# A change to a kernel

A Trainium2 kernel in Tile for eight cores. Each change is traced through the code before it is run; then its result is given, and at the end why.

## The inputs

From the reference program:

~~~python
D_MODEL = 1024
BATCH = 1
SEQ = 1024
DEPTH = 2
GRID_W = 64
CTX_LEN = 256
N_MIXERS = 4
EPS = 1e-6
ROPE_THETA = 10000.0
Q_BLOCK = 128
FNET_GROUPS = 8
FNET_GROUP_DIM = D_MODEL // FNET_GROUPS
DIFF_HEAD_DIM = 64
DIFF_HEADS = D_MODEL // (2 * DIFF_HEAD_DIM)
HGRN_EXPAND = 128
HGRN_HEADS = D_MODEL // HGRN_EXPAND
HGRN_HEAD_V = D_MODEL // HGRN_HEADS
HGRN_FORGET_DIM = HGRN_HEADS * HGRN_EXPAND
HGRN_CHUNK = 64
GQA_HEAD_DIM = 128
GQA_Q_HEADS = D_MODEL // GQA_HEAD_DIM
GQA_KV_HEADS = 2
GQA_GROUP = GQA_Q_HEADS // GQA_KV_HEADS
D_FF = -(-8 * D_MODEL // (3 * 256)) * 256
N_FNET_LAYERS = len(range(0, DEPTH, N_MIXERS))
N_DIFF_LAYERS = len(range(1, DEPTH, N_MIXERS))
N_HGRN_LAYERS = len(range(2, DEPTH, N_MIXERS))
N_GQA_LAYERS = len(range(3, DEPTH, N_MIXERS))
kernel_name = 'hybrid_interleaved_dit_trunk'
_drawn_inputs = setup_float32
def setup_float32(seed: int = 0) -> dict:
    key = jax.random.key(0)
    ks = iter(jax.random.split(key, 32))
    D = D_MODEL
    def nrm(shape, scale):
        return jax.random.normal(next(ks), shape, jnp.float32) * scale
    def gain(shape):
        return 1.0 + nrm(shape, 0.05)
    return {
        'x': nrm((BATCH, SEQ, D), 1.0),
        'c': nrm((BATCH, D), 1.0),
        'ctx': nrm((BATCH, CTX_LEN, D), 1.0),
        'c_ctx': nrm((D,), 1.0),
        'w_ada': nrm((DEPTH, D, 6 * D), 0.5 * D ** -0.5),
        'b_ada': nrm((DEPTH, 6 * D), 0.02),
        'norm_gain': gain((DEPTH, 2, D)),
        'ffn_w_in': nrm((DEPTH, D, 2 * D_FF), D ** -0.5),
        'ffn_w_out': nrm((DEPTH, D_FF, D), D_FF ** -0.5),
        'fnet_w_out': nrm((N_FNET_LAYERS, D, D), D ** -0.5),
        'fnet_b_out': nrm((N_FNET_LAYERS, D), 0.02),
        'diff_w_in': nrm((N_DIFF_LAYERS, D, 3 * D), D ** -0.5),
        'diff_q_gain': gain((N_DIFF_LAYERS, 2, DIFF_HEAD_DIM)),
        'diff_k_gain': gain((N_DIFF_LAYERS, 2, DIFF_HEAD_DIM)),
        'diff_lambda': nrm((N_DIFF_LAYERS, 4, DIFF_HEAD_DIM), 0.1),
        'diff_subln_gain': gain((N_DIFF_LAYERS, 2 * DIFF_HEAD_DIM)),
        'diff_w_out': nrm((N_DIFF_LAYERS, D, D), D ** -0.5),
        'hgrn_w_in': nrm((N_HGRN_LAYERS, D, 5 * D), D ** -0.5),
        'hgrn_lower_bound': nrm((2, DEPTH, HGRN_FORGET_DIM), 1.0),
        'hgrn_norm_gain': gain((N_HGRN_LAYERS, HGRN_HEAD_V)),
        'hgrn_w_out': nrm((N_HGRN_LAYERS, D, D), D ** -0.5),
        'gqa_w_in': nrm((N_GQA_LAYERS, D, (GQA_Q_HEADS + 2 * GQA_KV_HEADS) * GQA_HEAD_DIM), D ** -0.5),
        'gqa_q_gain': gain((N_GQA_LAYERS, GQA_HEAD_DIM)),
        'gqa_k_gain': gain((N_GQA_LAYERS, GQA_HEAD_DIM)),
        'gqa_w_out': nrm((N_GQA_LAYERS, D, D), D ** -0.5),
    }
def setup_float32(seed=0):
    import zlib
    import numpy as np
    out = dict(_drawn_inputs(seed))
    spreads = {}
    factors = {'fnet_b_out': 8.0,
     'diff_q_gain': 8.0,
     'diff_k_gain': 8.0,
     'diff_lambda': 4.231,
     'diff_subln_gain': 5.649}
    for name, (base, spread) in spreads.items():
        noise = np.random.default_rng([zlib.crc32(name.encode()), seed]).standard_normal(out[name].shape)
        drawn = base * np.exp(spread * noise) if base else spread * noise
        out[name] = __import__('jax').numpy.asarray(drawn.astype(out[name].dtype))
    for name, factor in factors.items():
        out[name] = (out[name] * factor).astype(out[name].dtype)
    return out
def setup_inputs():
    return {k: jnp.asarray(v).astype(jnp.bfloat16) for k, v in setup_float32(0).items()}
~~~

## The kernel

This version passes the check below.

~~~python
import math
from contextlib import ExitStack
import numpy as np
import concourse.bass as bass
from concourse import mybir
BF = mybir.dt.bfloat16
F16 = mybir.dt.float16
F32 = mybir.dt.float32
ACTF = mybir.ActivationFunctionType
ALU = mybir.AluOpType
AX = mybir.AxisListType
GROUPS = [list(range(8))]
WARM = (10, 8, 8, 6, 0)
D = 1024
FF = 2816
EPS = 1e-6
LAM_INIT = 0.8 - 0.6 * math.exp(-0.3)
CORES = ("core_a", "core_b", "hbm")
TD = mybir.DependencyInfo(mybir.DependencyClass.Sync, mybir.DependencyReason.DATA)
def input_shard_spec():
    return {}
def _dft_tables():
    n = np.arange(512)[:, None]
    r = np.arange(256)[None]
    ae = 2 * np.pi * ((n * 2 * r) % 1024) / 1024
    ao = 2 * np.pi * ((n * (2 * r + 1)) % 1024) / 1024
    ce, se, co, so = np.cos(ae), np.sin(ae), np.cos(ao), np.sin(ao)
    se[:, 0] = np.where(np.arange(512) % 2 == 0, 1.0, -1.0)
    t = np.concatenate([ce, se, co, so], 1).reshape(4, 128, 1024).transpose(1, 0, 2)
    return np.ascontiguousarray(t.reshape(128, -1)).astype(np.float16)
def _const16():
    c = np.arange(128)
    a = 2 * np.pi * ((c[:, None] * c[None]) % 128) / 128
    perm = np.zeros((128, 128))
    perm[c, (c // 64) * 64 + (c % 64 + 32) % 64] = 1.0
    blk = (c[:, None] // 64 == c[None] // 64).astype(float)
    sel = np.zeros((128, 256))
    sel[c, 96 + c // 4] = 1.0
    t = np.stack([np.cos(a), np.sin(a), -np.sin(a), np.eye(128), perm, blk, sel[:, :128], sel[:, 128:]], 1)
    return np.ascontiguousarray(t.reshape(128, -1)).astype(np.float16)
def _rope_tables():
    tok = np.arange(1024).reshape(8, 2, 64).transpose(1, 0, 2).reshape(-1)
    f = 10000.0 ** (-np.arange(16) / 16.0)
    ang = np.concatenate([(tok // 64)[:, None] * f, (tok % 64)[:, None] * f], 1)
    cos, sin = np.cos(ang), np.sin(ang)
    d = np.arange(128) % 64
    C = cos[:, d % 32].T
    S = sin[:, d % 32].T * np.where(d < 32, -1.0, 1.0)[:, None]
    return np.concatenate([C, S], 1).astype(np.float16)
def kernel(tc, ins, outs):
    nc = tc.nc
    pid = nc.partition_id()
    V, S, PE, GP = nc.vector, nc.scalar, nc.tensor, nc.gpsimd
    dft_d = nc.inline_tensor(_dft_tables(), name="dft_tab")
    c16_d = nc.inline_tensor(_const16(), name="c16_tab")
    rope_d = nc.inline_tensor(_rope_tables(), name="rope_tab")
    es = ExitStack()
    with es:
        es.enter_context(tc.manual_schedule())
        P = es.enter_context(tc.tile_pool(name="persist", bufs=1))
        ring = es.enter_context(tc.tile_pool(name="ring", bufs=8))
        oring = es.enter_context(tc.tile_pool(name="oring", bufs=11))
        big = []
        hold = [None]
        def wdma(out, in_, lag=3):
            d = nc.sync.dma_start(out=out, in_=in_)
            if len(big) >= lag:
                tc.add_manual_dep(d.ins, big[-lag].ins.name, TD, reason="queue depth")
            if hold[0] is not None:
                tc.add_manual_dep(d.ins, hold[0].ins.name, TD, reason="exchange first")
            big.append(d)
            return d
        def rtile(shape, dt=BF):
            return ring.tile(shape, dt, name="rw", tag="rw")
        def load_cols(src, c0, n, dyn=False, lag=3, mid=None):
            w = rtile([128, 8, n])
            s = src.rearrange("(k p) f -> p k f", p=128)
            for h in range(2):
                if h == 1 and mid is not None:
                    mid()
                wdma(w[:, 4 * h:4 * h + 4, :], s[:, 4 * h:4 * h + 4, bass.ds(c0, n) if dyn else slice(c0, c0 + n)], lag)
            return w
        def a2a(dst, src, pat):
            with tc.collective(replica_groups=GROUPS, shared_outs=[dst], sems=1) as cc:
                (recv,) = cc.sems
                inc = cc.remote_dma_broadcast_einops(dst, src, remote_sem=recv, rearrange=pat)
                cc.wait_inc(recv, inc, acquire=[dst])
        def ag(dst, src, pat="R p f -> S p R f"):
            with tc.collective(replica_groups=GROUPS, shared_outs=[dst], sems=1) as cc:
                (recv,) = cc.sems
                inc = cc.remote_dma_broadcast_einops(dst, src, remote_sem=recv, repeat=pat)
                cc.wait_inc(recv, inc, acquire=[dst])
        WK = es.enter_context(tc.tile_pool(name="work", bufs=1))
        XO = es.enter_context(ExitStack())
        xown = XO.enter_context(tc.tile_pool(name="xo", bufs=1)).tile([128, D], BF, name="xown")
        nc.sync.dma_start(out=xown[:], in_=ins["x"][0][bass.ds(pid * 128, 128), :])
        cstat = XO.enter_context(tc.tile_pool(name="xc", bufs=1)).tile([128, 256], BF, name="cstat")
        nc.sync.dma_start(out=cstat[:], in_=ins["ctx"][0][bass.ds(pid * 32, 32), :].rearrange("t (q c) -> (t q) c", q=4))
        rows = P.tile([71, 128], BF, name="rows")
        def row(r0, n, src):
            nc.sync.dma_start(out=rows[r0:r0 + n, :], in_=src)
        c16 = P.tile([128, 8, 128], F16, name="c16")
        Cc, Sc, nSc, ident, perm, blk = (c16[:, i, :] for i in range(6))
        eps = P.tile([128, 1], F32, name="eps")
        V.memset(eps[:], EPS)
        identb = P.tile([128, 128], BF, name="identb")
        onesb = P.tile([128, 128], BF, name="onesb")
        V.memset(onesb[:], 1.0)
        blkb = P.tile([128, 128], BF, name="blkb")
        ones = P.tile([128, 128], F16, name="ones")
        V.memset(ones[:], 1.0)
        dmy = P.tile([128, 1], F32, name="dmy")
        def preload(func):
            S.activation(dmy[:], eps[:], func)
        vecs = P.tile([128, 71], F32, name="vecs")
        mods = [P.tile([128, 48, 2], F32, name=f"mods{i}") for i in range(2)]
        xT = P.tile([128, 8, 160], F32, name="xT")
        cond = P.tile([128, 8, 2], F16, name="cond")
        HALF = ((0, 64), (64, 160))
        psF = es.enter_context(ExitStack())
        PSB = [psF.enter_context(tc.psum_pool(name="psF", bufs=1)), 5]
        def mm():
            return PSB[0].tile([128, 512], F32, name="mm", tag="mm" if len(PSB) == 2 else "st", bufs=PSB[1])
        def tpt(dt):
            return PSB[0].tile([128, 2048 // mybir.dt.size(dt)], dt, name="tp", tag="tp", bufs=2)
        def sst():
            return PSB[0].tile([128, 512], F32, name="ssp", tag="ssp", bufs=1)
        def ada(i, w, t0, n, r0):
            ps = mm()
            for t in range(n):
                for k in range(8):
                    PE.matmul(ps[:, 2 * t:2 * t + 2], w[:, k, t * 128:(t + 1) * 128], cond[:, k, :], start=k == 0, stop=k == 7)
            own = P.tile([128, n, 2], F32, name=f"modown{i}{t0}")
            V.tensor_tensor(own[:], ps[:, 0:2 * n].rearrange("p (t w) -> p t w", w=2),
                            vecs[:, r0:r0 + n].unsqueeze(2).broadcast_to([128, n, 2]), op=ALU.add)
            return mods[i][:, t0:t0 + 8 * n, :].rearrange("p (r t) w -> p r (t w)", r=8), own[:].rearrange("p t w -> p (t w)")
        def scale_of(i, j):
            a = P.tile([128, 8, 2], F32, name=f"a{i}{j}")
            sc = mods[i][:, (3 * j + 1) * 8:(3 * j + 2) * 8, :]
            g = vecs[:, 16 + (2 * i + j) * 8:24 + (2 * i + j) * 8].unsqueeze(2).broadcast_to([128, 8, 2])
            V.scalar_tensor_tensor(a[:], sc, 1.0, g, op0=ALU.add, op1=ALU.mult)
            return a
        def shift_of(i, j):
            return mods[i][:, 3 * j * 8:(3 * j + 1) * 8, :]
        def gate_of(i, j):
            return mods[i][:, (3 * j + 2) * 8:(3 * j + 3) * 8, :]
        def warm(n):
            if n:
                ps = mm()
                for _ in range(n):
                    PE.matmul(ps[:], ident, c16[:, 0:4, :].rearrange("p a b -> p (a b)"), start=True, stop=True)
        class Stat:
            def __init__(self, n):
                self.n, self.ps, self.pend = n, sst(), []
            def push(self, m, xap, nm=1):
                sq = WK.tile([128, 512], BF, name="sq", tag="sq", bufs=4)
                S.activation(sq[:, 0:nm * self.n].rearrange("p (m t) -> p m t", m=nm), xap, ACTF.Square)
                self.pend += [(m + i, sq[:, i * self.n:(i + 1) * self.n]) for i in range(nm)]
            def flush(self, keep=0):
                while len(self.pend) > keep:
                    m, sq = self.pend.pop(0)
                    PE.matmul(self.ps[:, 0:self.n], onesb[:], sq, start=m == 0, stop=m == 7)
            def rstd(self):
                self.flush()
                rs = WK.tile([128, 128], F32, name="nrs", tag="nrs", bufs=2)
                S.activation(rs[:, 0:self.n], self.ps[:, 0:self.n], ACTF.Abs_reciprocal_sqrt, bias=eps[:], scale=1.0 / D)
                return rs
        def premod(xsrc, n, a, g0=0, g1=8, eng=None, xa=None):
            if xa is None:
                xa = WK.tile([128, 8, 96], F32, name="xa", tag="xa", bufs=2)
            eng = eng or V
            eng.tensor_tensor(xa[:, g0:g1, 0:64], xsrc[:, g0:g1, 0:64], a[:, g0:g1, 0:1].broadcast_to([128, g1 - g0, 64]), op=ALU.mult)
            if n > 64:
                eng.tensor_tensor(xa[:, g0:g1, 64:n], xsrc[:, g0:g1, 64:n], a[:, g0:g1, 1:2].broadcast_to([128, g1 - g0, n - 64]), op=ALU.mult)
            return xa
        def modulate(dst, xa, rs, n, sh):
            for h in range(2):
                ms = slice(4 * h, 4 * h + 4)
                end = V.tensor_tensor((dst if sh is None else xa)[:, ms, 0:n], xa[:, ms, 0:n], rs[:, 0:n].unsqueeze(1).broadcast_to([128, 4, n]), op=ALU.mult)
                if sh is None:
                    continue
                V.tensor_tensor(dst[:, ms, 0:64], xa[:, ms, 0:64], sh[:, ms, 0:1].broadcast_to([128, 4, 64]), op=ALU.add)
                if n > 64:
                    V.tensor_tensor(dst[:, ms, 64:n], xa[:, ms, 64:n], sh[:, ms, 1:2].broadcast_to([128, 4, n - 64]), op=ALU.add)
            return end
        def residual(m, hf, ps, gate):
            x = xT[:, m, HALF[hf][0]:HALF[hf][1]]
            V.scalar_tensor_tensor(x[:, 0:64], ps[:, 0:64], gate[:, m, 0:1], x[:, 0:64], op0=ALU.mult, op1=ALU.add)
            if hf == 1:
                V.scalar_tensor_tensor(x[:, 64:96], ps[:, 64:96], gate[:, m, 1:2], x[:, 64:96], op0=ALU.mult, op1=ALU.add)
        hT = P.tile([128, 8, 160], F16, name="hT")
        with tc.tile_pool(name="fnet", bufs=1) as FP:
            xcol = FP.tile([128, 8, 128], BF, name="xcol")
            wdma(xcol[:], ins["x"][0].rearrange("(t p) c -> p t c", p=128)[:, :, bass.ds(pid * 128, 128)], 2)
            nc.sync.dma_start(out=c16[:].rearrange("p a b -> p (a b)"), in_=c16_d[:])
            tab = FP.tile([128, 4, 2, 512], F16, name="tab")
            for q in range(2):
                wdma(tab[:, 2 * q:2 * q + 2].rearrange("p a b c -> p (a b c)"), dft_d[:, q * 2048:(q + 1) * 2048], 2)
            row(0, 8, ins["c"].rearrange("a (k p) -> (a k) p", p=128))
            row(8, 8, ins["c_ctx"].rearrange("(k p) -> k p", p=128))
            row(68, 2, ins["b_ada"][0].rearrange("(t p) -> t p", p=128)[bass.ds(pid, 9), :][::8, :])
            row(70, 1, ins["norm_gain"][0, 0].rearrange("(t p) -> t p", p=128)[bass.ds(pid, 1), :])
            ctxc = FP.tile([128, 2, 128], BF, name="ctxc")
            nc.sync.dma_start(out=ctxc[:], in_=ins["ctx"][0].rearrange("(t p) c -> p t c", p=128)[:, :, bass.ds(pid * 128, 128)])
            wown = FP.tile([128, 8, 2, 128], BF, name="wown")
            wsrc = ins["w_ada"][0].rearrange("(k p) f -> p k f", p=128)
            for j in range(2):
                wdma(wown[:, :, j, :], wsrc[:, :, bass.ds(j * D + pid * 128, 128)])
            ctxown = FP.tile([32, D], BF, name="ctxown")
            rowsb = FP.tile([64, 128], BF, name="rowsb")
            brow = ins["b_ada"].rearrange("i (t p) -> i t p", p=128)
            def small():
                nc.sync.dma_start(out=ctxown[:], in_=ins["ctx"][0][bass.ds(pid * 32, 32), :])
                nc.sync.dma_start(out=rowsb[0:32, :], in_=ins["norm_gain"].rearrange("i j (k p) -> (i j k) p", p=128))
                nc.sync.dma_start(out=rowsb[32:40, :], in_=ins["fnet_b_out"].rearrange("a (k p) -> (a k) p", p=128))
                nc.sync.dma_start(out=rowsb[40:44, :], in_=brow[0][bass.ds(pid * 4 + 16, 4), :])
                nc.sync.dma_start(out=rowsb[44:46, :], in_=brow[1][bass.ds(pid * 2, 2), :])
                nc.sync.dma_start(out=rowsb[46:50, :], in_=brow[1][bass.ds(pid * 4 + 16, 4), :])
            wada0 = load_cols(ins["w_ada"][0], 2 * D + pid * 512, 512, True, mid=small)
            wf = [load_cols(ins["fnet_w_out"][0], 0, 512)]
            u = FP.tile([128, 2, 514], F16, name="u")
            v = FP.tile([128, 2, 514], F16, name="v")
            GP.memset(v[:], 0.0)
            junk = FP.tile([128, D], BF, name="junk")
            ssx = FP.tile([128, 2], F32, name="ssx")
            S.activation(junk[:], xown[:], ACTF.Square, accum_out=ssx[:, 0:1])
            S.activation(junk[:, 0:256], cstat[:], ACTF.Square, accum_out=ssx[:, 1:2])
            preload(ACTF.Abs_reciprocal_sqrt)
            ssall = FP.tile([128, 8, 2], F32, name="ssall")
            ag(ssall[:], ssx[:])
            V.tensor_copy(identb[:], ident)
            sel = FP.tile([128, 224], BF, name="sel")
            V.tensor_copy(sel[:], c16[:, 6:8, :].rearrange("p a b -> p (a b)")[:, 0:224])
            rst = FP.tile([128, 10], F32, name="rst")
            S.activation(rst[:, 0:8], ssall[:, :, 0], ACTF.Abs_reciprocal_sqrt, bias=eps[:], scale=1.0 / D)
            hl = FP.tile([128, 2, 8], BF, name="hl")
            V.tensor_copy(hl[:, 0, :], ssall[:, :, 1])
            V.tensor_tensor(hl[:, 1, :], ssall[:, :, 1], hl[:, 0, :], op=ALU.subtract)
            warm(4)
            cps = sst()
            for j in range(4):
                PE.matmul(cps[:, 0:4].rearrange("p (h t) -> p h t", h=2), sel[:, 96 - 32 * j:224 - 32 * j], hl[:, :, j::4], start=j == 0, stop=j == 3)
            warm(WARM[0] - 6)
            xp = tpt(BF)
            for m in range(8):
                PE.transpose(xp[:, m * 128:(m + 1) * 128], xown[:, m * 128:(m + 1) * 128], identb[:])
            xn = FP.tile([128, 10, 128], F16, name="xn")
            xs = FP.tile([128, 4, 128], F16, name="xs")
            xd = FP.tile([128, 4, 128], F16, name="xd")
            for t in range(4):
                S.activation(xn[:, 4 + t, :], xcol[:, 4 + t, :], ACTF.Copy, scale=rst[:, 4 + t:5 + t])
                V.tensor_scalar(xn[:, t, :], xcol[:, t, :], rst[:, t:t + 1], None, op0=ALU.mult)
            V.tensor_tensor(xs[:], xn[:, 0:4, :], xn[:, 4:8, :], op=ALU.add)
            V.tensor_tensor(xd[:], xn[:, 0:4, :], xn[:, 4:8, :], op=ALU.subtract)
            ch = FP.tile([128, 4], F32, name="ch")
            V.tensor_copy(ch[:], cps[:, 0:4])
            V.tensor_tensor(ch[:, 0:2], ch[:, 0:2], ch[:, 2:4], op=ALU.add)
            S.activation(rst[:, 8:10], ch[:, 0:2], ACTF.Abs_reciprocal_sqrt, bias=eps[:], scale=1.0 / D)
            vp = tpt(BF)
            PE.transpose(vp[:, 0:71], rows[:], identb[0:71, 0:71])
            V.tensor_copy(vecs[:, 0:16], vp[:, 0:16])
            V.tensor_copy(vecs[:, 68:71], vp[:, 68:71])
            preload(ACTF.Silu)
            S.activation(cond[:].rearrange("p k w -> p w k"), vecs[:, 0:16].rearrange("p (w k) -> p w k", w=2), ACTF.Silu)
            S.copy(xT[:, :, 0:128], xp[:].rearrange("p (m t) -> p m t", m=8))
            for t in range(2):
                V.tensor_scalar(xn[:, 8 + t, :], ctxc[:, t, :], rst[:, 8 + t:9 + t], None, op0=ALU.mult)
            pre = FP.tile([128, 3], F32, name="pre")
            V.tensor_scalar(pre[:, 0:1], vecs[:, 69:70], 1.0, None, op0=ALU.add)
            for w, n in ((0, 1024), (1, 256)):
                V.tensor_scalar(pre[:, 1 + w:2 + w], vecs[:, 70:71], 1.0 / math.sqrt(n * 128.0), None, op0=ALU.mult)
            pe_, po_, pc = mm(), mm(), mm()
            for t in range(4):
                PE.matmul(pe_[:], xs[:, t, :], tab[:, t, 0, :], start=t == 0, stop=t == 3)
            for t in range(4):
                PE.matmul(po_[:], xd[:, t, :], tab[:, t, 1, :], start=t == 0, stop=t == 3)
            pown = sst()
            for j in range(2):
                for k in range(8):
                    PE.matmul(pown[:, 2 * j:2 * j + 2], wown[:, k, j, :], cond[:, k, :], start=k == 0, stop=k == 7)
            osh = FP.tile([128, 2], F32, name="osh")
            osc = FP.tile([128, 2], F32, name="osc")
            for w, n in ((0, 1024), (1, 256)):
                V.tensor_scalar(osc[:, w:w + 1], pown[:, 2 + w:3 + w], pre[:, 0:1], pre[:, 1 + w:2 + w], op0=ALU.add, op1=ALU.mult)
                V.tensor_scalar(osh[:, w:w + 1], pown[:, w:w + 1], vecs[:, 68:69], n / math.sqrt(n * 128.0), op0=ALU.add, op1=ALU.mult)
            for t in range(2):
                PE.matmul(pc[:, 0:256], xn[:, 8 + t, :], tab[:, t, 0, ::2], start=t == 0, stop=t == 1)
            for w, n in ((0, 1024), (1, 256)):
                h = n // 2
                sc = osc[:, w:w + 1]
                if w == 0:
                    V.tensor_scalar(u[:, 0, 0:512:2], pe_[:, 0:256], sc, None, op0=ALU.mult)
                    V.tensor_scalar(u[:, 0, 1:512:2], po_[:, 0:256], sc, None, op0=ALU.mult)
                    S.activation(v[:, 0, 2:512:2], pe_[:, 257:512], ACTF.Copy, scale=sc)
                    S.activation(v[:, 0, 1:512:2], po_[:, 256:512], ACTF.Copy, scale=sc)
                    vz = pe_[:, 256:257]
                else:
                    V.tensor_scalar(u[:, 1, 0:h], pc[:, 0:h], sc, None, op0=ALU.mult)
                    S.activation(v[:, 1, 1:h], pc[:, h + 1:2 * h], ACTF.Copy, scale=sc)
                    vz = pc[:, h:h + 1]
                V.tensor_scalar(u[:, w, 0:1], u[:, w, 0:1], osh[:, w:w + 1], None, op0=ALU.add)
                V.tensor_scalar(u[:, w, h:h + 1], vz, sc, None, op0=ALU.mult)
            yA = FP.tile([128, 8, 160], F16, name="yA")
            for w, h in ((0, 512), (1, 128)):
                lo, hi = mm(), mm()
                PE.matmul(lo[:, 0:h], Cc, u[:, w, 0:h], start=True, stop=False)
                PE.matmul(lo[:, 0:h], nSc, v[:, w, 0:h], start=False, stop=True)
                PE.matmul(hi[:, 0:h], Cc, u[:, w, 1:h + 1], start=True, stop=False)
                PE.matmul(hi[:, 0:h], Sc, v[:, w, 1:h + 1], start=False, stop=True)
                a, b = (0, 128) if w == 0 else (128, 160)
                V.tensor_copy(yA[:, 0:4, a:b], lo[:, 0:h].rearrange("p (s t) -> p s t", s=4))
                yw = S.copy(yA[:, 4:8, a:b], hi[:, 0:h][:, ::-1].rearrange("p (s t) -> p s t", s=4))
            vpb = tpt(BF)
            PE.transpose(vpb[:, 0:50], rowsb[0:50, :], identb[0:50, 0:50])
            V.tensor_copy(vecs[:, 16:66], vpb[:, 0:50])
            md, mo = ada(0, wada0, 16, 4, 56)
            warm(WARM[1])
            preload(ACTF.Abs_reciprocal_sqrt)
            V.tensor_copy(blkb[:], blk)
            xp2 = tpt(BF)
            for m in range(8):
                PE.transpose(xp2[:, m * 32:(m + 1) * 32], ctxown[:, m * 128:(m + 1) * 128], identb[0:32, 0:32])
            S.copy(xT[:, :, 128:160], xp2[:, 0:256].rearrange("p (m t) -> p m t", m=8))
            yT = FP.tile([128, 8, 160], F16, name="yT")
            hold[0] = yw
            wf.append(load_cols(ins["fnet_w_out"][0], 512, 512))
            with tc.collective(replica_groups=GROUPS, shared_outs=[md, yT[:]], sems=2) as cc:
                i1 = cc.remote_dma_broadcast_einops(yT[:], yA[:], remote_sem=cc.sems[1], rearrange="R p S f -> S p R f")
                i0 = cc.remote_dma_broadcast_einops(md, mo, remote_sem=cc.sems[0], repeat="R p f -> S p R f")
                cc.wait_inc(cc.sems[0], i0, acquire=[md])
                cc.wait_inc(cc.sems[1], i1, acquire=[yT[:]])
            gb = FP.tile([128, 8, 2], F32, name="gb")
            g01 = gate_of(0, 0)
            V.tensor_tensor(gb[:], g01, vecs[:, 48:56].unsqueeze(2).broadcast_to([128, 8, 2]), op=ALU.mult)
            def add_bias(a, b, w):
                V.tensor_tensor(xT[:, :, a:b], xT[:, :, a:b], gb[:, :, w:w + 1].broadcast_to([128, 8, b - a]), op=ALU.add)
            add_bias(0, 64, 0)
            a02, sh02 = scale_of(0, 1), shift_of(0, 1)
            def wf_half(hf, ms, st):
                a, b = HALF[hf]
                for m in ms:
                    ps = mm()
                    for k in range(8):
                        PE.matmul(ps[:, 0:b - a], wf[m // 4][:, k, (m % 4) * 128:(m % 4 + 1) * 128], yT[:, k, a:b], start=k == 0, stop=k == 7)
                    residual(m, hf, ps, g01)
                    st.push(m, xT[:, m:m + 1, a:b])
                    st.flush(3)
            st = None
            for hf, (a, b) in enumerate(HALF):
                st = Stat(b - a)
                wf_half(hf, range(8), st)
                if hf == 0:
                    add_bias(64, 128, 0)
                    add_bias(128, 160, 1)
                xa = premod(xT[:, :, a:b], b - a, a02)
                rs = st.rstd()
                modulate(hT[:, :, a:b], xa, rs, b - a, sh02)
            preload(ACTF.Silu)
        XO.close()
        psF.close()
        actT = P.tile([128, 22, 160], BF, name="actT")
        def load_in(i, c):
            w = rtile([128, 8, 2, 256])
            wi = ins["ffn_w_in"][i].rearrange("(k p) f -> p k f", p=128)
            for a in range(2):
                wdma(w[:, :, a, :], wi[:, :, a * FF + c * 256:a * FF + (c + 1) * 256])
            return w
        def load_out(i, c):
            w = oring.tile([128, 2, 1024], BF, name="ow", tag="ow")
            wdma(w[:], ins["ffn_w_out"][i].rearrange("(j p) d -> p j d", p=128)[:, 2 * c:2 * c + 2, :])
            return w
        def up_mm(w, h, a, b):
            n = b - a
            pg, pu_ = mm(), mm()
            for ps, g in ((pg, 0), (pu_, 1)):
                for j in range(2):
                    for k in range(8):
                        PE.matmul(ps[:, j * n:(j + 1) * n], w[:, k, g, j * 128:(j + 1) * 128], h[:, k, a:b], start=k == 0, stop=k == 7)
            return pg, pu_
        def up_act(c, pgu, a, b):
            n = b - a
            sl = WK.tile([128, 320], F32, name="sl", tag="sl", bufs=2)
            S.activation(sl[:, 0:2 * n], pgu[0][:, 0:2 * n], ACTF.Silu)
            V.tensor_tensor(actT[:, 2 * c:2 * c + 2, a:b], sl[:, 0:2 * n].rearrange("p (j t) -> p j t", j=2),
                            pgu[1][:, 0:2 * n].rearrange("p (j t) -> p j t", j=2), op=ALU.mult)
        def up(c, w, h, a, b):
            up_act(c, up_mm(w, h, a, b), a, b)
        QP = es.enter_context(ExitStack())
        Q = QP.enter_context(tc.tile_pool(name="qkv", bufs=1, reuse_waits="tile"))
        rope = Q.tile([128, 2, 1024], F16, name="rope")
        rows2 = Q.tile([3, 128], BF, name="rows2")
        lamb = Q.tile([128, 4, 64], BF, name="lamb")
        vec2 = P.tile([128, 3], F32, name="vec2")
        nlam = P.tile([128, 1], F32, name="nlam")
        kz = [P.tile([128, 1280], F16, name=f"kz{c}") for c in range(2)]
        qz = [P.tile([128, 1024], F16, name=f"qz{c}") for c in range(2)]
        va = P.tile([128, 10, 130], BF, name="va")
        for c in range(2):
            oth = slice(64 - 64 * c, 128 - 64 * c)
            GP.memset(kz[c][oth], 1.0)
        GP.memset(va[:, :, 128:129], 1.0)
        mz = [P.tile([128, 128], F16, name=f"mz{i}") for i in range(3)]
        for m_ in mz:
            GP.memset(m_[:], 0.0)
        psG = es.enter_context(ExitStack())
        PSB[1] = 4
        PSB[0] = psG.enter_context(tc.psum_pool(name="psG", bufs=1, reuse_waits="tile"))
        accA = PSB[0].tile([128, 8, 64], F32, name="accA", tag="accA")
        accB = [PSB[0].tile([128, n, 96], F32, name=f"accB{n}", tag=f"accB{n}") for n in (5, 3)]
        def acc(m, hf):
            if hf == 0:
                return accA[:, m, :]
            return accB[0][:, m, :] if m < 5 else accB[1][:, m - 5, :]
        def out_mm(ow, j, m, hf):
            a, b = HALF[hf]
            PE.matmul(acc(m, hf), ow[j // 2][:, j % 2, m * 128:(m + 1) * 128], actT[:, j, a:b], start=False, stop=j == 21 and (m == 7 or (m == 4 and hf == 1)))
        zw = P.tile([128, 128], BF, name="zw")
        GP.memset(zw[:], 0.0)
        zx = P.tile([128, 512], BF, name="zx")
        GP.memset(zx[:], 0.0)
        for a_, n in ((accB[0], 480), (accB[1], 288), (accA, 512)):
            PE.matmul(a_[:].rearrange("p a t -> p (a t)"), zw[:], zx[:, 0:n], start=True, stop=False)
        def out_all(j, hfs=(0, 1)):
            for m in range(8):
                for hf in hfs:
                    out_mm(ow, j, m, hf)
        SPLIT = 9
        win0, ow = [], []
        for c in range(11):
            win0.append(load_in(0, c))
            ow.append(load_out(0, c))
            if c == 7:
                wada1 = load_cols(ins["w_ada"][1], pid * 256, 256, True)
        for i, nm in enumerate(("diff_q_gain", "diff_k_gain")):
            nc.sync.dma_start(out=rows2[i:i + 1, :], in_=ins[nm].rearrange("a c d -> a (c d)"))
        nc.sync.dma_start(out=rows2[2:3, :], in_=ins["diff_subln_gain"][:, :])
        nc.sync.dma_start(out=lamb[:], in_=ins["diff_lambda"].rearrange("a j d -> a (j d)").broadcast_to([128, 256]).rearrange("p (j d) -> p j d", j=4))
        wqkv = rtile([128, 8, 3, 128])
        wsrc = ins["diff_w_in"][0].rearrange("(k p) (s f) -> p k s f", p=128, s=3)
        for i in (1, 0, 2):
            wdma(wqkv[:, :, i, :], wsrc[:, :, i, bass.ds(pid * 128, 128)])
        nc.sync.dma_start(out=rope[:].rearrange("p a b -> p (a b)"), in_=rope_d[:])
        for hf in range(2):
            for c in range(2):
                up(c, win0[c], hT, *HALF[hf])
        for c in range(2, SPLIT):
            up(c, win0[c], hT, 0, 160)
            for j in (2 * c - 4, 2 * c - 3):
                out_all(j)
        g02 = gate_of(0, 1)
        HP = es.enter_context(ExitStack())
        H = HP.enter_context(tc.tile_pool(name="hall", bufs=1, reuse_waits="tile"))
        hh = [H.tile([128, 8, 64], F16, name="hA"), H.tile([128, 8, 96], F16, name="hB")]
        hall = [H.tile([128, 8, 8, 64], F16, name="hallA"), H.tile([128, 8, 8, 96], F16, name="hallB")]
        def out_pe(hf):
            for g0, g1 in (((0, 5), (5, 8)) if hf == 1 else ((0, 8),)):
                for m in range(g0, g1):
                    for j in range(20, 22):
                        out_mm(ow, j, m, hf)
        def out_gate(hf, g0, g1):
            n = g1 - g0
            src = accA[:] if hf == 0 else accB[0 if g0 == 0 else 1][:]
            which = "B" if n == 5 else "A"
            w = HALF[hf][1] - HALF[hf][0]
            tmp = WK.tile([128, 480 if n == 5 else 512], F32, name="rtmp" + which, tag="rtmp" + which, bufs=1)[:, 0:n * w].rearrange("p (m t) -> p m t", m=n)
            V.tensor_tensor(tmp[:, 0:n, 0:64], src[:, :, 0:64], g02[:, g0:g1, 0:1].broadcast_to([128, n, 64]), op=ALU.mult)
            if hf == 1:
                V.tensor_tensor(tmp[:, 0:n, 64:96], src[:, :, 64:96], g02[:, g0:g1, 1:2].broadcast_to([128, n, 32]), op=ALU.mult)
            return tmp
        def out_add(hf, st, g0, g1, tmp):
            a, b = HALF[hf]
            for e0, e1 in (((0, 4), (4, 8)) if hf == 0 else ((g0, g1),)):
                V.tensor_tensor(xT[:, e0:e1, a:b], xT[:, e0:e1, a:b], tmp[:, e0 - g0:e1 - g0, 0:b - a], op=ALU.add)
                st.push(e0, xT[:, e0:e1, a:b], e1 - e0)
                xas[hf] = premod(xT[:, :, a:b], b - a, a11, e0, e1, GP if e0 == 0 else V, xas[hf])
        xas = [None, None]
        ag(*ada(1, wada1, 0, 2, 60))
        a11, sh11 = scale_of(1, 0), shift_of(1, 0)
        up(9, win0[9], hT, *HALF[0])
        for j in (14, 15):
            out_all(j)
        up(9, win0[9], hT, *HALF[1])
        for j in (16, 17):
            out_all(j)
        for hf in range(2):
            up(10, win0[10], hT, *HALF[hf])
        preload(ACTF.Abs_reciprocal_sqrt)
        for j in (18, 19):
            out_all(j, (0,))
        out_pe(0)
        for j in (18, 19):
            out_all(j, (1,))
        out_pe(1)
        sh16 = Q.tile([128, 8, 2], F16, name="sh16")
        V.tensor_copy(sh16[:], sh11)
        sts = [Stat(64), Stat.__new__(Stat)]
        sts[1].n, sts[1].pend = 96, []
        out_add(0, sts[0], 0, 8, out_gate(0, 0, 8))
        rs = sts[0].rstd()
        tmp = out_gate(1, 0, 5)
        modulate(hh[0], xas[0], rs, 64, None)
        bps = mm()
        def bias_mm(i):
            for k in range(8):
                PE.matmul(bps[:, 2 * i:2 * i + 2], wqkv[:, k, i, :], sh16[:, k, :], start=k == 0, stop=k == 7)
        bias_mm(1)
        bias_mm(0)
        warm(WARM[2])
        CC = es.enter_context(ExitStack())
        cc = CC.enter_context(tc.collective(replica_groups=GROUPS, shared_outs=[hall[0][:], hall[1][:]], sems=2))
        hpat = [(hall[hf][:].rearrange("p r k t -> p r (k t)"), hh[hf][:].rearrange("p k t -> p (k t)")) for hf in range(2)]
        inca = cc.remote_dma_broadcast_einops(*hpat[0], remote_sem=cc.sems[0], repeat="R p f -> S p R f")
        out_add(1, sts[1], 0, 5, tmp)
        tmp = out_gate(1, 5, 8)
        out_add(1, sts[1], 5, 8, tmp)
        sts[1].ps = sst()
        rs = sts[1].rstd()
        hold[0] = modulate(hh[1], xas[1], rs, 96, None)
        wada2 = load_cols(ins["w_ada"][1], 2 * D + pid * 512, 512, True)
        bias_mm(2)
        lt = Q.tile([128, 2, 64], F32, name="lt")
        ls = Q.tile([128, 4], F32, name="ls")
        rp2 = mm()
        PE.matmul(rp2[:, 0:3], rows2[:], identb[0:3, 0:3], start=True, stop=True)
        V.tensor_copy(vec2[:], rp2[:, 0:3])
        V.tensor_scalar(vec2[:, 0:1], vec2[:, 0:1], 0.125, None, op0=ALU.mult)
        V.tensor_scalar(vec2[:, 2:3], vec2[:, 2:3], 1.0 - LAM_INIT, None, op0=ALU.mult)
        gq, gk, gsub = (vec2[:, i:i + 1] for i in range(3))
        warm(WARM[3])
        incb = cc.remote_dma_broadcast_einops(*hpat[1], remote_sem=cc.sems[1], repeat="R p f -> S p R f")
        cc.wait_inc(cc.sems[0], inca, acquire=[hall[0][:]])
        cc.wait_inc(cc.sems[1], incb, acquire=[hall[1][:]])
        CC.close()
        V.tensor_tensor(lt[:], lamb[:, 0:4:2, :], lamb[:, 1:4:2, :], op=ALU.mult)
        V.tensor_reduce(ls[:, 0:2], lt[:], axis=AX.X, op=ALU.add)
        bvec = Q.tile([128, 3, 2], F32, name="bvec")
        bg = Q.tile([128, 2, 2], F32, name="bg")
        V.tensor_copy(bvec[:].rearrange("p a b -> p (a b)"), bps[:, 0:6])
        V.tensor_tensor(bg[:], bvec[:, 0:2, :], vec2[:, 0:2].unsqueeze(2).broadcast_to([128, 2, 2]), op=ALU.mult)
        psG.close()
        AT = es.enter_context(ExitStack())
        PB = AT.enter_context(tc.psum_pool(name="psB", bufs=1, reuse_waits="tile"))
        def mmq():
            return PB.tile([128, 512], F32, name="mmq", tag="st", bufs=2)
        KC = ((0, 512), (768, 1280), (512, 768))
        mxs = {}
        def p1(qt, ch):
            k0, k1 = KC[ch]
            if qt not in mxs:
                mxs[qt] = P.tile([128, 2, 3], F32, name="mx", tag="mx", bufs=4)
            sp = PB.tile([128, 2, 512], F32, name="sp", tag="sp", bufs=2)
            for c in range(2):
                r = slice(64 * c, 64 * c + 64)
                PE.matmul(sp[:, c, 0:k1 - k0], qz[c][r, qt * 128:(qt + 1) * 128], kz[c][r, k0:k1], start=True, stop=True)
            V.tensor_reduce(mxs[qt][:, :, ch], sp[:, :, 0:k1 - k0], axis=AX.X, op=ALU.max)
            if ch == 2:
                mr = P.tile([128, 2], F32, name="mr", tag="mr", bufs=2)
                V.tensor_reduce(mr[:], mxs[qt][:], axis=AX.X, op=ALU.max)
                V.tensor_scalar(mz[qt % 3][:, 64::-64], mr[:], -1.0, None, op0=ALU.mult)
        def proj(i, mov, n):
            ps = mmq()
            out = ps[:, 0:n].rearrange("p (r t) -> p r t", r=8)
            for k in range(8):
                ins_ = PE.matmul(out, wqkv[:, k, i, :], mov(k), start=k == 0, stop=k == 7)
            return ps, ins_
        def ep1(ps, g, n):
            t16 = Q.tile([128, 512], F16, name="t16", tag="t16", bufs=3)
            sq = Q.tile([128, 512], BF, name="sqq", tag="sqq", bufs=3)
            i, w = (0 if g is gq else 1), (0 if n == 512 else 1)
            S.activation(t16[:, 0:n], ps[:, 0:n], ACTF.Identity, scale=g, bias=bg[:, i, w:w + 1])
            S.activation(sq[:, 0:n], ps[:, 0:n], ACTF.Square, bias=bvec[:, i, w:w + 1])
            return t16, sq, n
        def ep2(t, dst, d0, r0):
            t16, sq, n = t
            pss = PB.tile([128, 512], F32, name="pss", tag="o", bufs=2)
            PE.matmul(pss[:, 0:n], blkb[:], sq[:, 0:n], start=True, stop=True)
            rr = Q.tile([128, 512], F16, name="rr", tag="rr", bufs=2)
            S.activation(rr[:, 0:n], pss[:, 0:n], ACTF.Abs_reciprocal_sqrt, bias=eps[:], scale=1.0 / 64)
            if r0 is None:
                return t16, rr, None, dst, d0, r0, n
            prt = PB.tile([128, 512], F32, name="prt", tag="o", bufs=2)
            PE.matmul(prt[:, 0:n], perm, t16[:, 0:n], start=True, stop=True)
            r1 = Q.tile([128, 512], F16, name="r1", tag="r1", bufs=2)
            GP.tensor_tensor(r1[:], t16[:], rope[:, 0, r0:r0 + 512], op=ALU.mult)
            return r1, rr, prt, dst, d0, r0, n
        def ep3(t):
            rot, rr, prt, dst, d0, r0, n = t
            if prt is not None:
                r2 = Q.tile([128, 512], F16, name="r2", tag="r2", bufs=2)
                sm = Q.tile([128, 512], F16, name="rot", tag="rot", bufs=2)
                V.tensor_tensor(r2[:], prt[:], rope[:, 1, r0:r0 + 512], op=ALU.mult)
                V.tensor_tensor(sm[:], rot[:], r2[:], op=ALU.add)
                rot = sm
            for c in range(2):
                own = slice(64 * c, 64 * c + 64)
                V.tensor_tensor(dst[c][own, d0:d0 + n], rot[own, 0:n], rr[own, 0:n], op=ALU.mult)
        def v1(ps, n):
            vt = Q.tile([128, 512], BF, name="vt", tag="vt", bufs=2)
            w = 0 if n == 512 else 1
            S.activation(vt[:, 0:n], ps[:, 0:n], ACTF.Identity, bias=bvec[:, 2, w:w + 1])
            return vt
        def v2(vt, n, t0):
            tp = PB.tile([128, 512], BF, name="vtp", tag="o", bufs=2)
            for i in range(n // 128):
                PE.transpose(tp[:, i * 128:(i + 1) * 128], vt[:, i * 128:(i + 1) * 128], identb[:])
            S.copy(va[:, t0:t0 + n // 128, 0:128], tp[:, 0:n].rearrange("p (a b) -> p a b", b=128))
        def lat(hf):
            return lambda k: hall[hf][:, :, k, 0:64]
        ka, _ = proj(1, lat(0), 512)
        e_ka = ep1(ka, gk, 512)
        qa, _ = proj(0, lat(0), 512)
        e_qa = ep1(qa, gq, 512)
        ep3(ep2(e_ka, kz, 0, 0))
        pva, _ = proj(2, lat(0), 512)
        ep3(ep2(e_qa, qz, 0, 0))
        vta = v1(pva, 512)
        kb, hold[0] = proj(1, lat(1), 512)
        e_kb = ep1(kb, gk, 512)
        p1(0, 0)
        p1(1, 0)
        v2(vta, 512, 0)
        kc_, _ = proj(1, lambda k: hall[1][:, :, k, 64:96], 256)
        x_kb = ep2(e_kb, kz, 768, 512)
        e_kc = ep1(kc_, gk, 256)
        ep3(x_kb)
        qb, _ = proj(0, lat(1), 512)
        x_kc = ep2(e_kc, kz, 512, None)
        e_qb = ep1(qb, gq, 512)
        ep3(x_kc)
        p1(0, 1)
        p1(0, 2)
        pvb, _ = proj(2, lat(1), 512)
        x_qb = ep2(e_qb, qz, 512, 512)
        vtb = v1(pvb, 512)
        p1(1, 1)
        p1(1, 2)
        pvc, _ = proj(2, lambda k: hall[1][:, :, k, 64:96], 256)
        preload(ACTF.Exp)
        S.activation(ls[:, 2:4], ls[:, 0:2], ACTF.Exp)
        PSB[:] = [PB, 2, 0]
        ag(*ada(1, wada2, 16, 4, 62))
        PSB.pop()
        wo = [load_cols(ins["diff_w_out"][0], h * 512, 512) for h in range(2)]
        win1 = [load_in(1, c) for c in range(6)]
        wout1 = [load_out(1, c) for c in range(11)]
        oA = [P.tile([128, 8, 64], F16, name=f"oA{i}") for i in range(2)]
        oT = [P.tile([128, 8, 64], F16, name=f"oT{i}") for i in range(2)]
        mhalf = P.tile([128, 1], F32, name="mhalf")
        V.memset(mhalf[:], -0.5)
        HP.close()
        A_ = AT.enter_context(tc.tile_pool(name="att", bufs=1, reuse_waits="tile"))
        pTs, pos, ods, o16s = {}, {}, {}, {}
        def mrow(qt):
            mp = PB.tile([128, 128], F32, name="mp", tag="st", bufs=2)
            PE.matmul(mp[:], mz[qt % 3][:], ident, start=True, stop=True)
            copy = V.tensor_copy if qt == 7 else S.copy
            copy(qz[0][64:128, qt * 128:(qt + 1) * 128], mp[64:128, :])
            copy(qz[1][0:64, qt * 128:(qt + 1) * 128], mp[0:64, :])
        def p2(qt, u):
            if u == 0:
                pTs[qt] = A_.tile([128, 20, 128], BF, name="pT", tag="pT", bufs=3)
            st = PB.tile([128, 4, 128], F32, name="st", tag="st", bufs=2)
            for i in range(4):
                c, kt = divmod(4 * u + i, 10)
                PE.matmul(st[:, i, :], kz[c][:, kt * 128:(kt + 1) * 128], qz[c][:, qt * 128:(qt + 1) * 128], start=True, stop=True)
            S.activation(pTs[qt][:, 4 * u:4 * u + 4, :], st[:], ACTF.Exp)
        def av(qt, c):
            if c == 0:
                pos[qt] = PB.tile([128, 2, 130], F32, name="po", tag="o", bufs=2)
            for kt in range(10):
                PE.matmul(pos[qt][:, c, 0:129], pTs[qt][:, 10 * c + kt, :], va[:, kt, 0:129], start=kt == 0, stop=kt == 9)
        def diff(qt):
            po = pos[qt]
            rz = A_.tile([128, 2], F32, name="rz", tag="rz", bufs=2)
            V.reciprocal(rz[:], po[:, :, 128])
            V.tensor_tensor(rz[:, 1:2], rz[:, 1:2], nlam[:], op=ALU.mult)
            t1 = A_.tile([128, 128], F32, name="t1", tag="t1", bufs=2)
            V.tensor_scalar(t1[:], po[:, 1, 0:128], rz[:, 1:2], None, op0=ALU.mult)
            od = A_.tile([128, 128], F32, name="od", tag="od", bufs=2)
            V.scalar_tensor_tensor(od[:], po[:, 0, 0:128], rz[:, 0:1], t1[:], op0=ALU.mult, op1=ALU.add)
            ods[qt] = od
        def sub_sq(qt):
            t2 = A_.tile([128, 128], F32, name="t2", tag="t2", bufs=2)
            ss = A_.tile([128, 1], F32, name="oss", tag="oss", bufs=2)
            S.activation(t2[:], ods[qt][:], ACTF.Square, accum_out=ss[:])
            return ss
        def sub_rs(ss):
            rs = A_.tile([128, 1], F32, name="ors", tag="ors", bufs=2)
            S.activation(rs[:], ss[:], ACTF.Abs_reciprocal_sqrt, bias=eps[:], scale=1.0 / 128)
            return rs
        def sub_o(eng, qt, rs):
            o16s[qt] = A_.tile([128, 128], F16, name="o16", tag="o16", bufs=2)
            eng.tensor_scalar(o16s[qt][:], ods[qt][:], rs[:, 0:1], None, op0=ALU.mult)
        def subln(qt):
            ss = sub_sq(qt)
            GP.tensor_scalar(ss[:], ss[:], 1.0 / 128, EPS, op0=ALU.mult, op1=ALU.add)
            rs = A_.tile([128, 1], F32, name="ors", tag="ors", bufs=2)
            GP.tensor_tensor(rs[:], ss[:], mhalf[:], op=ALU.pow)
            sub_o(GP, qt, rs)
        def put(qt):
            tp = PB.tile([128, 128], F16, name="otp", tag="st", bufs=2)
            PE.transpose(tp[:], o16s[qt][:], ident)
            r = (qt % 4) * 2
            dst = oA[qt // 4][:, r:r + 2, :].rearrange("p a t -> p (a t)")
            if qt in (4, 5):
                V.tensor_scalar(dst, tp[:], gsub, None, op0=ALU.mult)
            else:
                S.activation(dst, tp[:], ACTF.Copy, scale=gsub)
        g11 = gate_of(1, 0)
        a12, sh12 = scale_of(1, 1), shift_of(1, 1)
        h1 = hT[:, :, 0:128]
        def wo_half(hf, ms, tile_):
            a, b = 64 * hf, 64 * hf + 64
            for m in ms:
                ps = tile_()
                for k in range(8):
                    g = PE.matmul(ps[:, 0:64], wo[m // 4][:, k, (m % 4) * 128:(m % 4 + 1) * 128], oT[hf][:, k, :], start=k == 0, stop=k == 7)
                V.scalar_tensor_tensor(xT[:, m, a:b], ps[:, 0:64], g11[:, m, 0:1], xT[:, m, a:b], op0=ALU.mult, op1=ALU.add)
                if hf == 1 and m % 4 == 3:
                    stl[hf].push(m - 3, xT[:, m - 3:m + 1, a:b], 4)
            return g
        class Half(Stat):
            def __init__(self):
                self.n, self.ps, self.pend = 64, None, []
        stl = [Half(), Half()]
        spp = []
        def mmp():
            if not spp:
                t = PB.tile([128, 2, 512], F32, name="sp", tag="sp", bufs=2)
                spp.extend((t[:, 1], t[:, 0]))
            return spp.pop()
        XC = es.enter_context(ExitStack())
        mrow(0)
        ep3(x_qb)
        for i in range(8):
            n1 = i + 2
            if i == 7:
                cc.wait_inc(cc.sems[0], inc0, acquire=[oT[0][:]])
            p2(i, 0)
            if i == 0:
                p1(2, 0)
            p2(i, 1)
            if i == 0:
                p1(2, 1)
                v2(vtb, 512, 6)
                v2(v1(pvc, 256), 256, 4)
                V.tensor_tensor(nlam[:], ls[:, 3:4], ls[:, 2:3], op=ALU.subtract)
                V.tensor_scalar(nlam[:], nlam[:], -LAM_INIT, None, op0=ALU.add)
            if i > 0:
                av(i - 1, 0)
            if i + 1 < 8:
                mrow(i + 1)
            if i > 1:
                subln(i - 2)
            p2(i, 2)
            if n1 < 8:
                p1(n1, 2)
            if i > 0:
                av(i - 1, 1)
            p2(i, 3)
            if i > 0:
                diff(i - 1)
            if n1 + 1 < 8:
                p1(n1 + 1, 0)
            p2(i, 4)
            if n1 + 1 < 8:
                p1(n1 + 1, 1)
            if i == 7:
                av(7, 0)
            if i > 1:
                put(i - 2)
            if i == 5:
                cc = XC.enter_context(tc.collective(replica_groups=GROUPS, shared_outs=[oT[0][:], oT[1][:]], sems=2))
                inc0 = cc.remote_dma_broadcast_einops(oT[0][:], oA[0][:], remote_sem=cc.sems[0], rearrange="R p S f -> S p R f")
        ss6 = sub_sq(6)
        preload(ACTF.Abs_reciprocal_sqrt)
        wo_half(0, (0,), mmp)
        av(7, 1)
        rs6 = sub_rs(ss6)
        diff(7)
        wo_half(0, (1,), mmp)
        sub_o(V, 6, rs6)
        ss7 = sub_sq(7)
        rs7 = sub_rs(ss7)
        wo_half(0, (2,), mmp)
        put(6)
        sub_o(V, 7, rs7)
        put(7)
        wo_half(0, (3,), mmp)
        xa = premod(xT[:, :, 0:64], 64, a12, 0, 4, eng=GP)
        inc1 = cc.remote_dma_broadcast_einops(oT[1][:], oA[1][:], remote_sem=cc.sems[1], rearrange="R p S f -> S p R f")
        cc.wait_inc(cc.sems[1], inc1, acquire=[oT[1][:]])
        XC.close()
        wo_half(0, range(4, 8), mmp)
        stl[0].push(0, xT[:, 0:4, 0:64], 4)
        stl[0].push(4, xT[:, 4:8, 0:64], 4)
        premod(xT[:, :, 0:64], 64, a12, 4, 8, xa=xa)
        stl[0].ps = mmp()
        rs = stl[0].rstd()
        modulate(h1[:, :, 0:64], xa, rs, 64, sh12)
        AT.close()
        QP.close()
        PSB[1] = 6
        PSB[0] = es.enter_context(tc.psum_pool(name="psC", bufs=1, reuse_waits="tile"))
        FN = es.enter_context(tc.tile_pool(name="fin", bufs=1, reuse_waits="tile"))
        id32 = P.tile([128, 128], F32, name="id32")
        x2n = FN.tile([128, D], F32, name="x2n")
        G2 = FN.tile([128, D], F32, name="G2")
        g12 = gate_of(1, 1)
        V.tensor_copy(id32[:], ident)
        warm(WARM[4])
        stl[1].ps = PSB[0].tile([128, 512], F32, name="ssp", tag="ssp", bufs=1)
        hold[0] = wo_half(1, range(8), mm)
        xa = premod(xT[:, :, 64:128], 64, a12)
        pg = [up_mm(win1[0], h1, 0, 64)]
        rs = stl[1].rstd()
        preload(ACTF.Silu)
        modulate(h1[:, :, 64:128], xa, rs, 64, sh12)
        up_act(0, pg[0], 0, 64)
        for c in range(1, 4):
            up(c, win1[c], h1, 0, 64)
        for c in range(6, 11):
            win1.append(load_in(1, c))
        dgs = []
        for m in range(8):
            dgs.append(FN.tile([128, 128], F16, name=f"dg{m}"))
            GP.tensor_scalar(dgs[m][:], ident, g12[:, m, 0:1], None, op0=ALU.mult)
        def natural(h):
            tp = mm()
            gp = mm()
            for q in range(4):
                m = h * 4 + q
                PE.transpose(tp[:, q * 128:(q + 1) * 128], xT[:, m, 0:128], id32[:])
                PE.matmul(gp[:, q * 128:(q + 1) * 128], ones, dgs[m][:], start=True, stop=True)
            S.copy(x2n[:, h * 512:(h + 1) * 512], tp[:])
            S.copy(G2[:, h * 512:(h + 1) * 512], gp[:])
        for c in range(4):
            up(c, win1[c], h1, 64, 128)
        for c in range(4, 11):
            up(c, win1[c], h1, 0, 128)
            if c in (6, 8):
                natural((c - 6) // 2)
        fin = FN.tile([128, D], BF, name="fin")
        fall = [FN.tile([128, 8, w], BF, name=f"fall{i}") for i, w in enumerate((256, 256, 256, 256))]
        TT = es.enter_context(ExitStack())
        PIECES = (256, 256, 256, 256)
        NP = len(PIECES)
        cut = [sum(PIECES[:i]) for i in range(NP + 1)]
        cc = TT.enter_context(tc.collective(replica_groups=GROUPS, shared_outs=[f[:] for f in fall], sems=NP))
        incs, stores = [], []
        def arrive(c):
            cc.wait_inc(cc.sems[c], incs[c], acquire=[fall[c][:]])
        for c in range(NP):
            cs, n = slice(cut[c], cut[c + 1]), PIECES[c]
            ps = mm()
            for j in range(22):
                PE.matmul(ps[:, 0:n], actT[:, j, 0:128], wout1[j // 2][:, j % 2, cs], start=j == 0, stop=j == 21)
            ft = FN.tile([128, 512], F32, name="ft", tag="ft", bufs=2)
            V.tensor_tensor(ft[:, 0:n], ps[:, 0:n], G2[:, cs], op=ALU.mult)
            last = V.tensor_tensor(fin[:, cs], ft[:, 0:n], x2n[:, cs], op=ALU.add)
            incs.append(cc.remote_dma_broadcast_einops(fall[c][:], fin[:, cs], remote_sem=cc.sems[c], repeat="R p f -> S p R f"))
            if c > 0:
                arrive(c - 1)
        arrive(NP - 1)
        TT.close()
        for c in range(NP):
            cs = slice(cut[c], cut[c + 1])
            d = nc.sync.dma_start(out=outs[0][0].rearrange("(r p) d -> p r d", p=128)[:, :, cs], in_=fall[c][:])
            if c == NP - 2:
                tc.add_manual_dep(d.ins, last.ins.name, TD, reason="the last exchange goes first")
~~~

## The check

Each version is built for the chip and then run in the instruction-level simulator with its race detector on. The run must end, and the outputs must be finite and agree with the reference within bounds. A version can fail by a data race, a semaphore race, a deadlock, NaN or inf, wrong values, a read of memory that it has not written, or a refusal by the build. The simulator fills memory that was never written with NaN and refuses most reads of bytes that still belong to an earlier tile. Tile gives a tile its slot at its first write; tiles of one tag take their slots in the order in which the code first writes them, while other ready work may be reordered; a deadlock over slots is found when the kernel is built.

## Change 1, to the kernel above

~~~diff
--- before.py
+++ after.py
@@ -629,17 +629,14 @@
         ep3(x_kc)
         p1(0, 1)
         p1(0, 2)
+        x_qb = ep2(e_qb, qz, 512, 512)
+        preload(ACTF.Exp)
         pvb, _ = proj(2, lat(1), 512)
-        x_qb = ep2(e_qb, qz, 512, 512)
+        ep3(x_qb)
+        p1(1, 1)
         vtb = v1(pvb, 512)
-        p1(1, 1)
-        p1(1, 2)
         pvc, _ = proj(2, lambda k: hall[1][:, :, k, 64:96], 256)
-        preload(ACTF.Exp)
         S.activation(ls[:, 2:4], ls[:, 0:2], ACTF.Exp)
-        PSB[:] = [PB, 2, 0]
-        ag(*ada(1, wada2, 16, 4, 62))
-        PSB.pop()
         wo = [load_cols(ins["diff_w_out"][0], h * 512, 512) for h in range(2)]
         win1 = [load_in(1, c) for c in range(6)]
         wout1 = [load_out(1, c) for c in range(11)]
@@ -707,7 +704,6 @@
             else:
                 S.activation(dst, tp[:], ACTF.Copy, scale=gsub)
         g11 = gate_of(1, 0)
-        a12, sh12 = scale_of(1, 1), shift_of(1, 1)
         h1 = hT[:, :, 0:128]
         def wo_half(hf, ms, tile_):
             a, b = 64 * hf, 64 * hf + 64
@@ -731,18 +727,18 @@
             return spp.pop()
         XC = es.enter_context(ExitStack())
         mrow(0)
-        ep3(x_qb)
         for i in range(8):
             n1 = i + 2
             if i == 7:
                 cc.wait_inc(cc.sems[0], inc0, acquire=[oT[0][:]])
             p2(i, 0)
             if i == 0:
+                p1(1, 2)
                 p1(2, 0)
             p2(i, 1)
             if i == 0:
+                v2(vtb, 512, 6)
                 p1(2, 1)
-                v2(vtb, 512, 6)
                 v2(v1(pvc, 256), 256, 4)
                 V.tensor_tensor(nlam[:], ls[:, 3:4], ls[:, 2:3], op=ALU.subtract)
                 V.tensor_scalar(nlam[:], nlam[:], -LAM_INIT, None, op0=ALU.add)
@@ -757,6 +753,12 @@
                 p1(n1, 2)
             if i > 0:
                 av(i - 1, 1)
+            if i == 1:
+                PSB[:] = [PB, 2, 0]
+                ag(*ada(1, wada2, 16, 4, 62))
+                PSB.pop()
+            if i == 3:
+                a12, sh12 = scale_of(1, 1), shift_of(1, 1)
             p2(i, 3)
             if i > 0:
                 diff(i - 1)
~~~

### Trace

1. The hunks in order.
   - Hunk 1: `x_qb = ep2(...)` (tag "o", two tiles) moves before `proj(2, lat(1))` (tag "st"). `preload(ACTF.Exp)` moves up, and `ep3(x_qb)` moves from after `mrow(0)` to before `p1(1, 1)`. `p1(1, 2)` and the `ag(*ada(1, wada2, ...))` block leave.
   - Hunk 2: `a12, sh12 = scale_of(1, 1), shift_of(1, 1)` leaves.
   - Hunk 3: `ep3(x_qb)` leaves; `p1(1, 2)` goes into i == 0 after `p2(0, 0)`; `v2(vtb, 512, 6)` goes before `p1(2, 1)`.
   - Hunk 4: the `ag` block runs at i == 1 after `av(0, 1)`; `a12`, `sh12` are made at i == 3.

2. Tag "o", two slots. `ep2(e_qb)` writes pss, then prt; earlier holders are x_kb's pss and prt and x_kc's pss. `ep3(x_kb)` and `ep3(x_kc)` precede, and x_kc has no prt. The new pss follows x_kb's prt, read by `r2` in `ep3(x_kb)`; the new prt follows x_kc's pss, read by rr. prt is now read by `ep3(x_qb)` before `v2` takes the next "o" slot. The slot cycle closes, with shorter holding than before.

3. Rings of the ep tiles: t16 and sqq have three slots; rr, r1, r2, rot have two. r1 for x_qb follows those of qa and kb, both consumed. rr for x_qb follows x_kb's and x_kc's; x_kb's is read by `ep3(x_kb)`, already issued. These close.

4. Tag "st" on entry to the loop: order qb, pvb, pvc, mp(0), st(0,0), and so on. pvb needs the slot two back, kc_ then qb. qb is read by `ep1(qb)`, before. pvc reuses qb's slot. mp(0) reuses pvb's, read by `vtb = v1(pvb, 512)`, which precedes. st(0,0) wants pvc's slot, whose only reader is `v2(v1(pvc, 256), 256, 4)`, issued after `p2(0, 0)` and `p2(0, 1)`. Was it so before? There the ada tile `mm()`, tag "st", came after pvc: order pvc, mm, mp(0), st(0,0).

5. So does a first write that waits for a reader issued later deadlock? With st(0,0) in pvc's slot, PE waits for ACT's `v1(pvc)` Identity. ACT's earlier instructions are the Exp of st(0,0) in `p2(0, 0)`, the Exp of `p2(0, 1)`, and v2's copy. Under `tc.manual_schedule()` an in-order ACT queue puts Exp(st(0,0)) ahead of `v1(pvc)`: Exp waits PE, PE waits v1, v1 waits Exp. In the earlier text too S.copy of mp(0) stood ahead of `v1(pvc)` in ACT's program, a similar shape, in a version stated to pass.

6. That resemblance must be resolved. The stated rules say other ready work may be reordered, but first writes of one tag keep code order, and `tc.manual_schedule()` keeps each engine's queue in the written order. `v1(pvc)` writes vt, tag "vt", two slots: vta and vtb precede. The third vt takes vta's slot, whose reader `v2(vta, 512, 0)` is long past. Thus `v1(pvc)` has its data once pvc's matmuls end. pvc's matmuls need hall[1] and wqkv, both present. By data v1 depends only on pvc, bvec and vt. Correction to step 5: its cycle needs st(0,0) in pvc's slot, and st(0,0) can likely follow mp(0) in the other slot.

7. Tag "sp", two slots: p1(1,1), p1(1,2), p1(2,0), p1(2,1); each is read by its own V reduction. `p1(1, 2)` needs mz[1], next read by mrow(1), which stands after it. mx has four buffers. For qz rows: mrow(0) writes row 64:128 of qz[0] and 0:64 of qz[1], columns 0:128; p1 reads own rows. `p1(1, 1)` uses qz columns 128:256 from qa. `p1(4, ...)` comes after `ep3(x_qb)`. Closed.

8. `v2(vtb)` before `p1(2, 1)` and v2(pvc): both vtp take "o" slots before po(0) at i == 1; va is filled before `av(0, 0)`.

9. The `ag` at i == 1: between `av(0, 1)` and `p2(1, 3)`. `ada` takes one "st" tile, `PSB[0].tile(..., "st", bufs=2)`, then V reads it with `vecs[:, 62:66]`; columns 16:66 were filled. One matmul writes 8 columns. Slot holders st(1,1), st(1,2) are read by Exp. wada2 stays in the ring slot: rw has eight buffers; are later ring tiles now ahead of its read?

10. Count rw tiles: wada0, wf0, wf1 (3), win0[0..7] (11), wada1 (12), win0[8..10] (15), wqkv (16), wada2 (17), wo ×2 (19), win1[0..5] (25). win1[5], number 25, takes the slot of number 17, wada2. Its write now waits for ada at i == 1, while it is coded before. The DMA waits on PE matmuls whose own inputs are cond and wada2, landed already. sync DMAs queued behind: wout1 c=0..10 on the same queue. Are these needed by ada? No. The exchange at i == 5 and win1 reads come later. wo, numbers 18 and 19, precede the stalled load. `hold[0]` is kb's matmul. Does the collective's own DMA sit behind the stalled sync load? It waits on ada's output, and that output depends on PE, V and ACT, not on the stalled load, so ada itself runs; the issuing queue of `remote_dma_broadcast_einops` is not printed. If sync, win1[5] is freed by the matmuls regardless. No cycle.

11. First reads of mods[1] 16:48: `g11` is a view; `a12` is made at i == 3 after the ag; the tile a11 exists. `wo_half` reads g11 after the loop; `sh12` and `a12` names are first used in premod after it. g12 later. The ag closes its collective before XC opens at i == 5, so `cc` is not nested. Inside `ag`, `cc` is local. The wait at i == 1 sits before `a12` by data.

12. Exp preload earlier: remaining ACT functions between are Identity, Copy, Square and `ls` Exp; rr's Abs_reciprocal_sqrt is coded before it. Table placement affects time only. Removing the earlier ag wait exposes nothing, since its `acquire` covers only columns 16:48 of `mods[1]`, first read at i == 3 after the ag.

13. The forecast is a pass. The riskiest access is st(0,0), written before `v1(pvc, 256)` is coded; it closes if st(0,0) can follow mp(0) in the other slot while pvc keeps its own. The remaining doubt is that slot order, and then win1[5] waiting for wada2.

Verdict before the run: it passes the check (chance of passing: 66 in 100).

### Result

The version passed the check.

## Why change 1 passed

A near version read memory that it had not written, or went out of bounds:

~~~text
concourse.bass_interp.WorkerFailure: Worker process crashed during simulation: 1 (exit code 1), 2 (exit code 1), 3 (exit code 1), 4 (exit code 1), 5 (exit code 1), 6 (exit code 1), 7 (exit code 1), 8 (exit code 1)
Worker 1 raised RuntimeError: Attempt to read data for sbuf tensor mods1_138 (id: 18) accessed memory that's uninitialized
(The other workers' errors are in this exception's `raised`, and on stderr.)
~~~

From that version to this one:

~~~diff
--- before.py
+++ after.py
@@ -705,5 +705,4 @@
                 S.activation(dst, tp[:], ACTF.Copy, scale=gsub)
         g11 = gate_of(1, 0)
-        a12, sh12 = scale_of(1, 1), shift_of(1, 1)
         h1 = hT[:, :, 0:128]
         def wo_half(hf, ms, tile_):
@@ -759,4 +758,6 @@
                 ag(*ada(1, wada2, 16, 4, 62))
                 PSB.pop()
+            if i == 3:
+                a12, sh12 = scale_of(1, 1), shift_of(1, 1)
             p2(i, 3)
             if i > 0:
~~~

The easiest place to break was the first read of `mods[1]` columns 16:48. `ag(*ada(1, wada1, 0, 2, 60))` fills only columns 0:16. `ag(*ada(1, wada2, 16, 4, 62))` fills 16:48, because `t0 + 8 * n` is 16 + 32. `scale_of(1, 1)` makes an instruction that reads columns 32:40.

The change moves that exchange to `if i == 1:` inside the loop. The near version moved it too, but left `a12, sh12 = scale_of(1, 1), shift_of(1, 1)` ahead of the loop. There the read was coded before any writer of those columns, so no dependency could hold it back, and the simulator stopped at `mods1_138`, "uninitialized". The passing version places the same line at `if i == 3:`, after the `ag`. Its `cc.wait_inc(recv, inc, acquire=[dst])` makes later reads of `dst` wait for the count. `shift_of` and `gate_of` are only views; their reads come after the loop.

The deciding rule comes from the code, and the message agrees: a dependency reaches back only to writes already coded. In the starting kernel the exchange stood before the `a12` line.

On a chip. No chip run of this version is shown, and a pass in the simulator leaves that open.

The trace in hindsight. Step 11 decided it: "`a12` is made at i == 3 after the ag".

Step 9 is false twice. "One matmul writes 8 columns": each writes 2, and 32 matmuls fill 8 columns. "Slot holders st(1,1), st(1,2)": `mrow(2)` comes between them, so the last two "st" tiles before ada are mp(2) and st(1,2); mp(2) is read by the two `copy(...)` lines of `mrow`, where `copy` is `S.copy` for that tile.

Steps 4 and 5 guess that st(0,0) must take pvc's slot. If slots come from whatever is free, st(0,0) can likely follow mp(0) while pvc keeps its own; which happened is not shown. The pass settles that neither this nor win1[5] waiting for wada2 deadlocks. Step 10 says rightly that the queue of the remote sends is not printed. Step 11 errs on one name: `sh12` is first used in `modulate`, not in `premod`, though that too comes after the loop. Step 12 lists a Square that is not there before the loop: after the moved `preload(ACTF.Exp)` the next Square is in `sub_sq(0)`, which `subln(0)` calls at i == 2. Neither slip changes the forecast.

To carry over. When an exchange that fills part of a buffer is moved later in the code, find every instruction, helper calls included, that reads those columns and check that each is still coded after it; a wait declared by the exchange holds later reads and writes of the buffers that it acquires, not reads coded before it.
